# A change to a kernel

A Trainium2 kernel in Tile. Each change is traced through the code before it is run; then its result is given, and at the end why.

## The inputs

From the reference program:

~~~python
D_MODEL = 1024
BATCH = 1
SEQ = 1024
DEPTH = 1
A_HEADS = D_MODEL // 128
A_HEAD_DIM = 64
A_WIDTH = A_HEADS * A_HEAD_DIM
A_PATTERNS = ((128, 1), (512, 4), (2048, 16))
BLK = 128
NEG = -1e30
B_HEADS = D_MODEL // 256
B_EXPAND = 128
B_HEAD_V = 128
B_WIDTH_K = B_HEADS * B_EXPAND
B_WIDTH = B_HEADS * B_HEAD_V
B_CHUNK = 64
FFN_HIDDEN = ((8 * D_MODEL // 3 + 255) // 256) * 256
PLE_DIM = 256
EPS = 1e-6
IN_SIZES = (A_WIDTH, A_WIDTH, A_WIDTH,
            B_WIDTH_K, B_WIDTH_K, B_WIDTH, B_WIDTH,
            D_MODEL, D_MODEL)
IN_TOTAL = sum(IN_SIZES)
IN_SPLITS = [int(s) for s in np.cumsum(IN_SIZES)[:-1]]
kernel_name = "hybrid_dilated_attn_hgrn2_gated_merge"
_first_inputs = setup_inputs
_narrow_inputs = setup_inputs
_drawn_inputs = setup_inputs
def setup_inputs(seed: int = 0) -> dict:
    key = jax.random.key(seed)
    ks = jax.random.split(key, 20)
    nrm = lambda k, shape, fan_in: jax.random.normal(k, shape, jnp.float32) * (fan_in ** -0.5)
    gain = lambda k, shape: 1.0 + 0.01 * jax.random.normal(k, shape, jnp.float32)
    return {
        "x": jax.random.normal(ks[0], (BATCH, SEQ, D_MODEL), jnp.float32),
        "p": jax.random.normal(ks[1], (DEPTH, BATCH, SEQ, PLE_DIM), jnp.float32),
        "norm_mix": gain(ks[2], (DEPTH, D_MODEL)),
        "w_in": nrm(ks[3], (DEPTH, D_MODEL, IN_TOTAL), D_MODEL),
        "hg_lb": 0.1 * jax.random.normal(ks[4], (DEPTH + 1, B_WIDTH_K), jnp.float32),
        "hg_norm": gain(ks[5], (DEPTH, B_HEAD_V)),
        "w_a_up": nrm(ks[6], (DEPTH, A_WIDTH, D_MODEL), A_WIDTH),
        "w_b_up": nrm(ks[7], (DEPTH, B_WIDTH, D_MODEL), B_WIDTH),
        "w_out": nrm(ks[8], (DEPTH, D_MODEL, D_MODEL), D_MODEL),
        "norm_ffn": gain(ks[9], (DEPTH, D_MODEL)),
        "w_gu": nrm(ks[10], (DEPTH, D_MODEL, 2 * FFN_HIDDEN), D_MODEL),
        "w_down": nrm(ks[11], (DEPTH, FFN_HIDDEN, D_MODEL), FFN_HIDDEN),
        "norm_ple": gain(ks[12], (DEPTH, D_MODEL)),
        "w_pe": nrm(ks[13], (DEPTH, PLE_DIM, D_MODEL), PLE_DIM),
        "w_pg": nrm(ks[14], (DEPTH, D_MODEL, D_MODEL), D_MODEL),
        "norm_final": gain(ks[15], (D_MODEL,)),
    }
def setup_inputs(seed=0):
    import zlib
    import numpy as np
    out = dict(_first_inputs(seed))
    spreads = {}
    factors = {}
    for name, (base, spread) in spreads.items():
        noise = np.random.default_rng([zlib.crc32(name.encode()), seed]).standard_normal(out[name].shape)
        drawn = base * np.exp(spread * noise) if base else spread * noise
        out[name] = __import__('jax').numpy.asarray(drawn.astype(out[name].dtype))
    for name, factor in factors.items():
        out[name] = (out[name] * factor).astype(out[name].dtype)
    return out
def setup_inputs(seed=0):
    out = dict(_narrow_inputs(seed))
    wider = {'norm_mix': 8.82, 'hg_norm': 12.0, 'norm_ffn': 9.75, 'norm_ple': 12.0, 'norm_final': 6.44}
    for name, times in wider.items():
        mean = out[name].mean()
        out[name] = (mean + times * (out[name] - mean)).astype(out[name].dtype)
    return out
def setup_inputs(seed=0):
    import zlib
    import numpy as np
    out = dict(_drawn_inputs(seed))
    spreads = {}
    factors = {'norm_ple': 3.035}
    for name, (base, spread) in spreads.items():
        noise = np.random.default_rng([zlib.crc32(name.encode()), seed]).standard_normal(out[name].shape)
        drawn = base * np.exp(spread * noise) if base else spread * noise
        out[name] = __import__('jax').numpy.asarray(drawn.astype(out[name].dtype))
    for name, factor in factors.items():
        out[name] = (out[name] * factor).astype(out[name].dtype)
    return out
~~~

## The kernel

This version passes the check below. Parts that the changes do not touch are left out, as marked.

~~~python
import math
from collections import deque
from contextlib import ExitStack
from itertools import chain, islice
import numpy as np
import concourse.bass as bass
import concourse.tile as tile
from concourse import mybir
from concourse._compat import with_exitstack
F32 = mybir.dt.float32
F32R = mybir.dt.float32r
U8 = mybir.dt.uint8
AF = mybir.ActivationFunctionType
ALU = mybir.AluOpType
PSUM = bass.MemoryType.PSUM
DRAM = bass.MemoryType.DRAM
P = 128
S = 1024
D = 1024
KD = D // P
NTOK = S // P
AW = 512
NPAIR = 4
HB = 4
FH = 2816
NF = FH // P
ORDER = (1, 5, 7, 2, 3, 4, 6)
DOWN_ORDER = (1, 5, 2, 6, 3, 7, 4)
NH = NF // 2
PARTS = ((0, 4), (4, 4), (8, 3))
WARM = 12
NSTART = 4
LEAD, EVERY = (1, 1), (1, 2)
Y_ROW, Y_PV, Y_START = (0.4, 0.9), (0.6, 0.8), 0.5
SCALE_A, SCALE_B = 0.9, (1.6, 1.3, 1.3, 1.3, 1.0)
EPS = 1e-6
LEVELS = (1, 2, 4, 8, 16, 32, 64)
V_MIX, V_FFN, V_PLE, V_FIN, V_LB0, V_LB1, V_HGN = 0, 8, 16, 24, 32, 36, 40
NVEC = 41
class Ring:
    count = 0
    def __init__(self, pool, tags):
        self.pool, self.tags, self.n = pool, list(tags), 0
    def next(self, shape, dtype, name):
        tag = self.tags[self.n % len(self.tags)]
        self.n += 1
        Ring.count += 1
        return self.pool.tile(list(shape), dtype, tag=tag, name=f"{name}_{Ring.count}")
class Filler:
    def __init__(self):
        self.queue, self.credit = deque(), 0.0
    def add(self, gen):
        self.queue.append(gen)
        return gen
    def step(self):
        gen = self.queue[0]
        try:
            return next(gen)
        except StopIteration:
            self.queue.popleft()
            return 0.0
    def run(self, us):
        self.credit += us
        while self.queue and self.credit > 0:
            self.credit -= self.step()
        if not self.queue:
            self.credit = 0.0
    def finish(self, gen=None):
        while self.queue if gen is None else gen in self.queue:
            self.step()
    def along(self, steps, scale):
        for us in steps:
            self.run(us * scale)
def drain(gen):
    for _ in gen:
        pass
def beside(steps, prep):
    for us in steps:
        next(prep, None)
        yield us
    drain(prep)
@with_exitstack
def block_kernel(ctx: ExitStack, tc: tile.TileContext, a: dict, out: bass.AP):
    nc = tc.nc
    pe, dve, act, pool = nc.tensor, nc.vector, nc.scalar, nc.gpsimd
    cp = ctx.enter_context(tc.tile_pool(name="cp", bufs=1))
    sm = ctx.enter_context(tc.tile_pool(name="sm", bufs=8))
    sb = ctx.enter_context(tc.tile_pool(name="sb", bufs=1))
    ps = ctx.enter_context(tc.tile_pool(name="ps", bufs=1, space=PSUM))
    dr = ctx.enter_context(tc.tile_pool(name="dr", bufs=1, space=DRAM))
    def ring(ids):
        return Ring(sb, [f"s{i}" for i in ids])
    def half_ring(ids):
        return Ring(sb, [f"h{i}" for i in ids])
    def pring(*tags):
        return Ring(ps, tags)
    ident = cp.tile([P, P], F32, name="ident")
    ones = cp.tile([P, P], F32, name="ones")
    lmask = cp.tile([P, len(LEVELS), P // 2], U8, name="lmask")
    vec = cp.tile([P, NVEC], F32, name="vec")
    eps = cp.tile([P, 1], F32, name="eps")
    ones_r = cp.tile([P, P], F32R, name="ones_r")
# ... lines 103 to 105 left out
    def f32(t):
        return t.bitcast(F32)
    RAW, HI, LO = ring(range(0, 3)), ring(range(3, 6)), ring([8, 6, 7])
    def weight(src, shape, hi_ring=None, lo_ring=None):
        raw = RAW.next(shape, F32, "wr")
        nc.sync.dma_start(raw, src)
        hi = (hi_ring or HI).next(shape, F32R, "wh")
        lo = (lo_ring or LO).next(shape, F32R, "wl")
        pool.tensor_scalar(hi, raw, 1.0, 0.0, ALU.mult, ALU.add)
        dve.tensor_sub(lo, raw, f32(hi))
        return hi, lo
    def weight_parts(src, shape):
        raw, hi, lo = RAW.next(shape, F32, "wr"), HI.next(shape, F32R, "wh"), LO.next(shape, F32R, "wl")
        def part(j):
            ks = slice(4 * j, 4 * j + 4)
            nc.sync.dma_start(raw[:, ks], src[:, ks])
            pool.tensor_scalar(hi[:, ks], raw[:, ks], 1.0, 0.0, ALU.mult, ALU.add)
            dve.tensor_sub(lo[:, ks], raw[:, ks], f32(hi)[:, ks])
        return (hi, lo), part
    def gemm_steps(dst, w, x, c0, n, ks, first=True, last=True):
        hi, lo = w
        for k in ks:
            xh, xl = x[k]
            pe.matmul(dst, hi[:, k, :], xh[:, c0 : c0 + n], start=first and k == ks[0], stop=False)
            pe.matmul(dst, hi[:, k, :], xl[:, c0 : c0 + n], start=False, stop=False)
            pe.matmul(dst, lo[:, k, :], xh[:, c0 : c0 + n], start=False, stop=last and k == ks[-1])
            yield 3 * 0.214 * n / 512
    def gemm(*args, **kw):
        drain(gemm_steps(*args, **kw))
    def newton(y, acc, tmp):
        dve.tensor_mul(tmp, y, y)
        dve.scalar_tensor_tensor(tmp, tmp, -0.5, acc, op0=ALU.mult, op1=ALU.mult)
        dve.scalar_tensor_tensor(y, tmp, 1.5, y, op0=ALU.add, op1=ALU.mult)
    def rstd_rep(dst, sq, bank, inv, t1, t2, first=True):
        pe.matmul(bank, ones, sq, start=first, stop=True)
        act.activation(dst, bank, AF.Abs_reciprocal_sqrt, bias=eps, scale=inv)
        act.activation(t1, bank, AF.Identity, bias=eps, scale=inv)
        newton(dst, t1, t2)
    def split(src, hr, lr):
        h, l = hr.next([P, S], F32R, "h"), lr.next([P, S], F32R, "l")
        act.copy(h, src)
        dve.tensor_sub(l, src, f32(h))
        return h, l
    def split_gain(src, gcol, hi, lo):
        act.activation(hi, src, AF.Identity, scale=vec[:, gcol : gcol + 1])
        dve.scalar_tensor_tensor(lo, src, vec[:, gcol : gcol + 1], f32(hi), op0=ALU.mult, op1=ALU.subtract)
    halves = c0, c1 = slice(0, 512), slice(512, 1024)
    def block(slots, src, eng=dve):
        t = slots.next([P, 2, 512], F32R, "B")
        act.copy(t[:, 0], src)
        eng.tensor_sub(t[:, 1], src, f32(t)[:, 0])
        return t[:, 0], t[:, 1]
    def right_b11(f, i, n, slots):
        return block(slots, f[i][:, c0])
    def right_t1(f, i, n, slots, eng=dve):
        dve.tensor_sub(f[i][:, c0], f[i][:, c1], f[i][:, c0])
        return block(slots, f[i][:, c0], eng)
    def right_t3(f, i, n, slots, eng=dve):
        pool.tensor_sub(f[i][:, c1], f[i + n][:, c1], f[i][:, c1])
        return block(slots, f[i][:, c1], eng)
    def right_b21(f, i, n, slots):
        return block(slots, f[i + n][:, c0])
    def right_b22(f, i, n, slots):
        return block(slots, f[i + n][:, c1])
    def right_t4(f, i, n, slots, t2=None, eng=dve):
        if t2 is None:
            t2 = f[i + n][:, c1]
            pool.tensor_sub(t2, t2, f[i][:, c0])
        dve.tensor_sub(f[i + n][:, c0], f[i + n][:, c0], t2)
        return block(slots, f[i + n][:, c0], eng)
    def right_t2(f, i, n, slots, t2=None, eng=dve):
        return block(slots, f[i + n][:, c1] if t2 is None else t2, eng)
    RIGHT = {1: right_b11, 5: right_t1, 7: right_t3, 2: right_b21, 3: right_b22, 4: right_t4, 6: right_t2}
    def product_part(dst, q, right, more, first, last):
        for k, (bh, bl) in enumerate(right):
            end = last and k == len(right) - 1
            pe.matmul(dst, q[:, 0, k], bh, start=first and not more and k == 0, stop=False, skip_group_check=more)
            pe.matmul(dst, q[:, 0, k], bl, start=False, stop=False, skip_group_check=more)
            pe.matmul(dst, q[:, 1, k], bh, start=False, stop=end, skip_group_check=more)
    def winograd(units, qr, sr, after=()):
# ... lines 186 to 203 left out
        left_gen, ahead, unit_gen = chain(lefts(), after), [], iter(enumerate(units))
        banks = (pring("b0", "b1", "b2", "ov"), pring("pt0", "pt1", "sp"))
        def next_left():
            ahead.extend(islice(left_gen, len(qr.tags) - len(ahead)))
            return ahead.pop(0)
        def product(dst, n, right, more):
            product_part(dst, next_left(), right[:n], more, True, True)
        def unit(right, tr):
            i, (_, _, n) = next(unit_gen)
            if i % 2 == 0:
                b1, b2, b3, b4 = (banks[0].next([P, 512], F32, "u") for _ in range(4))
            else:
                b1, b2 = (banks[1].next([P, 512], F32, "u") for _ in range(2))
                b34 = banks[1].next([P, 2, 512], F32, "u")
                b3, b4 = b34[:, 0], b34[:, 1]
            m, v = tr.next([P, 2, 512], F32, "m"), tr.next([P, 2, 512], F32, "v")
            bank = {1: b1, 2: b1, 3: b4, 4: b3, 5: b4, 6: b2, 7: b3}
            kept = {1: m[:, 0], 5: m[:, 1]}
            m57, u = v[:, 0], v[:, 1]
            for j in ORDER:
                product(bank[j], n, right[j], j in (2, 3, 4))
                if j in kept:
                    act.copy(kept[j], bank[j])
                if j == 7:
                    dve.tensor_add(m57, b3, kept[5])
                if j == 6:
                    dve.tensor_add(u, b2, kept[1])
                yield j, {2: b1, 3: b4, 4: b3, 7: m57, 6: u}.get(j)
        return unit, next_left
    H = ring(range(9, 25))
    SQ = ring([48])
    MS = pring("pt0", "pt1")
    TMP = ring([37, 38])
    w_s0, part_0 = weight_parts(a["w_in"][20], [P, KD, P])
    w_s1, part_1 = weight_parts(a["w_in"][21], [P, KD, P])
    XR, SQT = ring(range(25, 33)), ring(range(33, 37))
# ... lines 240 to 242 left out
    scratch = cp.tile([P, 1], F32, name="scratch")
    act.activation(scratch, eps, AF.Square)
    warm = MS.next([P, 512], F32, "warm")
    for _ in range(WARM):
# ... lines 247 to 250 left out
        for c, cs in enumerate(halves if k == 0 else [slice(0, S)]):
# ... lines 252 to 270 left out
    rs = ring([46]).next([P, S], F32, "rs")
    t1, t2 = TMP.next([P, S], F32, "t"), TMP.next([P, S], F32, "t")
    for c in range(2):
        cs = slice(c * 512, c * 512 + 512)
        rstd_rep(rs[:, cs], sqs[:, cs], MS.next([P, 512], F32, "ms"), 1.0 / D, t1[:, cs], t2[:, cs])
    MM = pring("b0", "b1", "b2", "sp", "ov")
    QK, VR, PT = ring(range(25, 34)), ring([39, 37, 38, 40, 36, 2, 5, 7]), ring([45, 48])
    PR = (ring([34, 35]), ring(range(41, 45)))
    EV, OT = half_ring([0, 1, 2]), half_ring([3])
    ya_dram = dr.tile([NPAIR, P, S], F32, name="ya_dram")
    yb_dram = dr.tile([HB, P, S], F32, name="yb_dram")
    sg_dram = dr.tile([16, P, S], F32, name="sg_dram")
    qk_dram = dr.tile([2 * NPAIR, P, S], F32, name="qk_dram")
    hg_dram = {n: dr.tile([HB, P, S], F32, name=f"hg{n}_dram") for n in "fkqg"}
    def proj_chunk(dst, w, c):
        cs = slice(c * 512, c * 512 + 512)
        b = MM.next([P, 512], F32, "mm")
        yield from gemm_steps(b, w, xg, c * 512, 512, range(KD))
        dve.tensor_mul(dst, b, rs[:, cs])
# ... lines 290 to 294 left out
        for cs in halves:
# ... lines 296 to 305 left out
    def nat_gemm(b, wts, t):
        ts_ = slice(t * P, (t + 1) * P)
        for k in range(KD):
            hi, lo = wts[k // 4]
            xh, xl = xg[k]
            pe.matmul(b, xh[:, ts_], hi[:, k % 4, :], start=(k == 0), stop=False)
            pe.matmul(b, xh[:, ts_], lo[:, k % 4, :], start=False, stop=False)
            pe.matmul(b, xl[:, ts_], hi[:, k % 4, :], start=False, stop=(k == KD - 1))
            yield 3 * 0.107
    def v_gemm(half, vs):
        wts = [weight(a["w_v"][half, j], [P, 4, 256]) for j in range(2)]
        for t in range(NTOK):
# ... lines 318 to 328 left out
    def gate_row(j):
        return (j % 2) * 8 + j // 2
    def gate_gemm(j, w=None):
        w = w or weight(a["w_in"][20 + j], [P, KD, P])
        for c in range(2):
            ev = EV.next([P, 512], F32, "gt")
            yield from proj_chunk(ev, w, c)
            nc.sync.dma_start(sg_dram[gate_row(j)][:, c * 512 : c * 512 + 512], ev)
    SEG = {1: (256,), 2: (256,), 3: (384,), 4: (512,), 5: (512, 256), 6: (512, 256), 7: (512, 384), 8: (512, 512)}
    def attend_rows(g, qkh, rows):
        q, kh, kl = qkh
        pr2 = None
        for i in range(4 * g, 4 * g + 4):
            n = (i + 1) * P
            sp = ps.tile([P, S], F32, tag="sp", name=f"sp{Ring.count}")
# ... lines 344 to 356 left out
            m = sm.tile([P, 1], F32, tag="m", name="m")
            den = sm.tile([P, 1], F32, tag="den", name="den")
            rd = sm.tile([P, 1], F32, tag="rd", name="rd")
# ... lines 360 to 368 left out
    def attend_values(p, h, g, rows, vs):
        hh = (2 * p + h) % 4
        s_, o_ = slice(64 * h, 64 * h + 64), slice(64 - 64 * h, 128 - 64 * h)
        ov = ps.tile([P, 512], F32, tag="ov", name=f"ov{p}{h}{g}")
        nj = 4 * g + 4
        def pv(j, c0, pth):
            lv = vs[j // 2][:, j % 2, hh].rearrange("p a d -> p (a d)")
            pe.matmul(ov[:, c0:], lv, pth[:, 0, c0:], start=(j == 0), stop=False)
            pe.matmul(ov[:, c0:], lv, pth[:, 1, c0:], start=False, stop=(j == nj - 1))
        behind = None
        for j in range(nj):
            i0 = max(0, j - 4 * g)
            pt = ps.tile([P, 512], F32, tag=f"pt{j % 2}", name=f"pt{p}{h}{g}{j}")
# ... lines 382 to 397 left out
    def together(values, rows, lead, every):
        yield from islice(rows, lead)
        for n, us in enumerate(values):
            yield us
            if n % every == every - 1:
                yield from islice(rows, 1)
        yield from rows
    HP = pring("sp", "pt0", "pt1", "ov")
    VN = ring([39, 37, 38, 40])
    FR, QR, GR, KR = ring([25, 29]), ring([26, 30]), ring([27, 28]), ring([33, 34])
    GS, AR = ring([31, 32]), ring([41, 7])
    QD, KN, ST = ring([42, 43]), ring([44]), ring([45])
    N1, N2, N3 = ring([48]), ring([47]), ring([36])
    def ib_gemm(half, vn):
        wts = [weight(a["w_ib"][half, j], [P, 4, 256]) for j in range(2)]
        vn += [VN.next([P, 4, 256], F32, "vn") for _ in range(2)]
        for t in range(NTOK):
            b = MM.next([P, 512], F32, "mm")[:, :256]
            yield from nat_gemm(b, wts, t)
            act.activation(vn[t // 4][:, t % 4, :], b, AF.Identity, scale=rn[:, t : t + 1])
    def hg_parts(hd):
        res = {n: r.next([P, S], F32, n) for n, r in (("f", FR), ("k", KR), ("q", QR), ("g", GR))}
        for n, t in res.items():
            nc.sync.dma_start(t, hg_dram[n][hd])
        return res
# ... lines 423 to 428 left out
        at, last = 0, f
# ... lines 430 to 437 left out
    def double(hl, res):
        view = lambda t: t.rearrange("p (n two h) -> p n two h", two=2, h=hl)
        whole = res["whole"][hl].rearrange("p (n two) -> p n two", two=2)
        kv, qv = view(res["k"]), view(res["qd"])
        eng = pool if hl == LEVELS[-1] else dve
        for t, half in ((kv, 0), (qv, 1)):
            by = whole[:, :, 1 - half : 2 - half]
            eng.tensor_mul(t[:, :, half, :], t[:, :, half, :], by if hl == 1 else by.to_broadcast([P, S // (2 * hl), hl]))
# ... lines 446 to 504 left out
        t1, t2 = N1.next([P, S], F32, "t1"), N2.next([P, S], F32, "t2")
# ... lines 506 to 523 left out
    lb, oml = cp.tile([P, HB], F32, name="lb"), cp.tile([P, HB], F32, name="oml")
    e0, e1 = cp.tile([P, HB], F32, name="e0"), cp.tile([P, HB], F32, name="e1")
# ... lines 526 to 535 left out
    TB = ([33, 34, 35, 36], [41, 42, 43, 44], [25, 29, 45, 48], [26, 30, 27, 31])
    right = {j: [] for j in (5, 7, 4, 6)}
    right[1], right[2], right[3] = (
        [(h[:, cs], l[:, cs]) for h, l in xg[k0 : k0 + 4]] for k0, cs in ((0, c0), (4, c0), (4, c1))
    )
# ... lines 541 to 545 left out
        for j, slot in zip((5, 7, 4, 6), TB[i]):
# ... lines 547 to 552 left out
    proj_unit, _ = winograd([(a["w_in"][i], a["w_in"][j], 4) for i, j in units], ring(range(3, 8)), ring([28, 32]))
    TG, EO = ring([37, 38, 39]), ring([40, 47, 8])
    def proj_dst(j):
        if j < 8:
            return qk_dram[j]
        return hg_dram["fg"[j % 2]][j // 2 - 4] if j < 16 else hg_dram["q"][j - 16]
    rn = cp.tile([P, NTOK], F32, name="rn")
    for tiles in units:
        done = dict(proj_unit(right, TG))
        e0, e1 = (EO.next([P, S], F32, "pj") for _ in range(2))
        dve.tensor_add(e0[:, c1], done[3], done[6])
        dve.tensor_add(e1[:, c0], done[4], done[6])
        pool.tensor_add(e1[:, c1], done[7], done[6])
        if tiles[0] < 8:
            dve.scalar_tensor_tensor(e0[:, c0], done[2], -0.125, rs[:, c0], op0=ALU.mult, op1=ALU.mult)
            dve.scalar_tensor_tensor(e0[:, c1], e0[:, c1], -0.125, rs[:, c1], op0=ALU.mult, op1=ALU.mult)
        else:
            dve.tensor_mul(e0[:, c0], done[2], rs[:, c0])
            dve.tensor_mul(e0[:, c1], e0[:, c1], rs[:, c1])
        pool.tensor_mul(e1, e1, rs)
        if 8 <= tiles[0] < 16:
            hd = tiles[0] // 2 - 4
# ... lines 575 to 590 left out
    MA, YA = ring(range(17, 25)), ring(range(9, 17))
    ya, ma = [], []
    def gates_a(d0):
        for d in range(d0, d0 + 4):
            ma.append(MA.next([P, S], F32, "ma"))
            nc.sync.dma_start(ma[d], sg_dram[d])
        for m in ma[d0:]:
            act.activation(m, m, AF.Sigmoid)
    def ya_parts():
        for j in range(NPAIR):
            yr = RAW.next([P, S], F32, "yr")
            nc.sync.dma_start(yr, ya_dram[j])
            ya.append(split(yr, YA, YA))
        yield 0.0
    def merge_a(d):
        w = weight(a["w_up"][d][:, :4], [P, 4, P])
        if d % 4 == 0:
            gates_a(d)
        m = ma[d]
        for c, cs in enumerate(halves):
            b = MM.next([P, 512], F32, "mm")
            yield from gemm_steps(b, w, ya, c * 512, 512, range(4))
            dve.tensor_mul(m[:, cs], b, m[:, cs])
    fill = Filler()
    gates = iter(range(NSTART, 16))
    def add_gates(n=None):
        for j in islice(gates, n):
            fill.add(gate_gemm(j))
# ... lines 619 to 621 left out
    MM = pring("b0", "b1", "b2")
    NB = ring([47]).next([P, S], F32, "nb")
    nc.sync.dma_start(NB, a["nb"])
    drain(v_gemm(0, vs[0]))
    RAW, HI, LO = ring([0, 1]), ring([3, 4]), ring([8, 6])
# ... lines 627 to 631 left out
    for (p, h, g), after in zip(groups, groups[1:] + [None]):
# ... lines 633 to 644 left out
        next_rows, ahead = [], iter(())
# ... lines 646 to 652 left out
    RAW, HI, LO = ring([0, 1, 2]), ring([3, 4, 5]), ring([8, 6])
    def overlapped(hd):
        front = chain(hg_start(hg[hd]) if hd else (), hg_scores(hg[hd])) if hd < HB else iter(())
        if hd:
            for us in hg_output(hd - 1, vn[(hd - 1) // 2], **hg[hd - 1]):
                yield us
                yield from islice(front, 1)
        if hd + 1 < HB:
            hg.append(hg_parts(hd + 1))
        yield from front
# ... lines 663 to 671 left out
    MM = pring("b0", "b1", "b2", "sp", "pt0", "pt1", "ov")
    def mm():
        return MM.next([P, 512], F32, "mm")
    LO = ring([8, 6, 7])
    YB, SG, MH = ring([27, 33, 37, 39, 31, 32, 43, 44]), ring([35, 36, 34, 40]), ring(range(9, 25))
    yb, mx, later = [], [], []
    def split_half(src, hl, cs):
        act.copy(hl[0][:, cs], src[:, cs])
        dve.tensor_sub(hl[1][:, cs], src[:, cs], f32(hl[0])[:, cs])
# ... lines 681 to 690 left out
        for cs in halves:
# ... lines 692 to 700 left out
    x1_dram = dr.tile([KD, P, S], F32, name="x1_dram")
    act_dram = dr.tile([NF, P, S], F32, name="act_dram")
    def pair(r, name):
        return [r.next([P, 512], F32, name) for _ in range(2)]
    def square(d, c, x, sums, sq_ring, eng):
        if d == 0:
            act.activation(sums[c], x, AF.Square)
        else:
            sq = sq_ring.next([P, 512], F32, "sq")
            act.activation(sq, x, AF.Square)
            eng.tensor_add(sums[c], sums[c], sq)
    def token_scale(rs, sums, tmps):
        for c in range(2):
            rstd_rep(rs[c], sums[c], mm(), 1.0 / D, tmps[0], tmps[1])
    RS = dict(zip(ORDER, [list(range(j, j + 4)) for j in (35, 39, 43, 9, 13, 17, 21)]))
    SUMS, RS2 = half_ring([0, 1]), half_ring([2, 3])
    XS, XG = ring([25, 26]), ring(range(27, 35))
    SLOTS = {j: ring(r) for j, r in RS.items()}
    sums = pair(SUMS, "sums")
    xs, right = [None] * KD, {j: [] for j in ORDER}
    for d in (0, 4, 1, 5, 2, 6, 3, 7):
# ... lines 722 to 728 left out
        for b, cs in zip(bs, halves):
# ... lines 730 to 733 left out
        xs[d] = g
        for c, cs in enumerate(halves):
            act.activation(g[:, cs], x[:, cs], AF.Identity, scale=vec[:, V_FFN + d : V_FFN + d + 1])
        for j in ORDER[:2] if d < 4 else ORDER[2:3]:
            right[j].append(RIGHT[j](xs, d % 4, 4, SLOTS[j]))
        if d >= 4:
            f = xs[d - 4]
            pool.tensor_sub(f[:, c0], g[:, c1], f[:, c0])
        for c, cs in enumerate(halves):
            square(d, c, x[:, cs], sums, RS2, pool)
    for j in ORDER[3:]:
        t2 = [(xs[i][:, c0],) if j in (4, 6) else () for i in range(4)]
        right[j] = [RIGHT[j](xs, i, 4, SLOTS[j], *t2[i]) for i in range(4)]
    first_dram = dr.tile([NH, P, 2, 512], F32, name="first_dram")
    second_dram = dr.tile([NH, P, 2, 512], F32, name="second_dram")
    t_dram = {j: dr.tile([NH, P, 512], F32, name=f"t{j}_dram") for j in (5, 7, 4, 6)}
    down_src = {1: first_dram[:, :, 0], 2: second_dram[:, :, 0], 3: second_dram[:, :, 1]}
    down_src.update({j: t for j, t in t_dram.items()})
    S_SLOTS = [ring([i]) for i in range(16, 22)]
    def down_lefts():
        need = {1: ((0, 0),), 5: ((1, 0), (1, 1)), 2: ((0, 1),), 6: ((0, 0),), 3: ((0, 1),), 7: ((0, 0), (1, 0)), 4: ((1, 1),)}
        sums = {}
        for j in DOWN_ORDER:
            for d in range(4):
                for p, (k0, n) in enumerate(PARTS):
                    raw = RAW.next([P, 2, n, P], F32, "w")
                    for i, (row, half) in enumerate(need[j]):
                        nc.sync.dma_start(raw[:, i], a[f"w_dn{p}"][d + 4 * row, half])
                    x, src = raw[:, 0], raw[:, 0]
                    if j == 5:
                        if p == 0:
                            sums[d, 0] = S_SLOTS[d].next([P, 2, n, P], F32, "s")
                        if p == 2 and d % 2 == 0:
                            sums[d, 2] = S_SLOTS[4 + d // 2].next([P, 2, n, P], F32, "s")
                    if j in (5, 6, 3):
                        src = sums[d - d % 2, 2][:, d % 2] if p == 2 else sums[d, 0][:, p]
                        if j == 5:
                            dve.tensor_add(src, x, raw[:, 1])
                        elif j == 6:
                            dve.tensor_sub(src, src, x)
                        else:
                            dve.tensor_sub(src, x, src)
                    if j == 7:
                        dve.tensor_sub(src, x, raw[:, 1])
                    q = QR.next([P, 2, n, P], F32R, "q")
                    act.copy(q[:, 0], src)
                    dve.tensor_sub(q[:, 1], src, f32(q)[:, 0])
                    yield q
    T, QR = ring([29, 30, 31, 34, 8]), ring(range(3, 8))
    ffn_unit, next_left = winograd(
        [(a["w_gu"][2 * ft], a["w_gu"][2 * ft + 1], 4) for ft in range(NF)], QR, ring([47, 48]), down_lefts()
    )
    BT, TT, TH = ring([25, 26]), ring([27]), half_ring([0, 1])
    DOWN_SLOTS = ring([28, 32, 33] + RS[1] + RS[5]), ring(RS[7] + RS[2] + RS[3][:3])
    STAGE = ring([26, 27])
    def down_rights(n, right):
        for i0 in range(0, NH, 2):
            m = min(2, NH - i0)
            t = STAGE.next([P, 2, 512], F32, "st")
            nc.sync.dma_start(t[:, :m], down_src[DOWN_ORDER[n]][i0 : i0 + m].rearrange("i p t -> p i t"))
            for i in range(m):
                right.append(block(DOWN_SLOTS[n % 2], t[:, i]))
                yield
    rs, down_right = None, {n: [] for n in range(len(DOWN_ORDER))}
    for ft in range(NF):
        done = {}
        if ft == NF - 1:
            ahead = down_rights(0, down_right[0])
        for j, r in ffn_unit(right, T):
            done[j] = r
            if ft == NF - 1:
                for _ in islice(ahead, {1: 6, 5: 5}.get(j, 0)):
                    pass
            if j == 2 and rs is not None:
                gs = T.next([P, S], F32, "gs")
                dve.tensor_mul(gs[:, c0], r, rs[0])
                act.activation(gs[:, c0], gs[:, c0], AF.Silu)
        if rs is None:
            rs = pair(RS2, "rs")
            t = ring([33]).next([P, 2, 512], F32, "t")
            token_scale(rs, sums, [t[:, 0], t[:, 1]])
            gs = T.next([P, S], F32, "gs")
            dve.tensor_mul(gs[:, c0], done[2], rs[0])
            act.activation(gs[:, c0], gs[:, c0], AF.Silu)
        us = T.next([P, S], F32, "us")
        if ft >= NH:
            bt = BT.next([P, 2, 512], F32, "bt")
            nc.sync.dma_start(bt[:, 0], first_dram[ft - NH, :, 1])
            nc.sync.dma_start(bt[:, 1], t_dram[5][ft - NH])
        dve.tensor_add(gs[:, c1], done[3], done[6])
        dve.tensor_mul(gs[:, c1], gs[:, c1], rs[1])
        act.activation(gs[:, c1], gs[:, c1], AF.Silu)
        dve.tensor_add(us[:, c0], done[4], done[6])
        pool.tensor_add(us[:, c1], done[7], done[6])
        dve.tensor_mul(us[:, c0], us[:, c0], gs[:, c0])
        dve.tensor_mul(us[:, c1], us[:, c1], gs[:, c1])
        halves_of = us.rearrange("p (c t) -> p c t", c=2)
# ... lines 831 to 845 left out
    XA, KEEP, OUT = ring([29, 30, 31, 34, 16, 17, 18, 19]), [ring([22, 23]), ring([24, 25])], ring([8, 48])
    xa, sums, x3 = {}, pair(SUMS, "sums"), {}
    SQ2 = ring([47])
    X3 = ring(RS[7] + RS[2] + [13, 14, 15, 20, 21, 24, 25, 26])
    def bank_set(n):
        if n == 0:
            return [ps.tile([P, 512], F32, tag=t, name=f"dn{t}{Ring.count}") for t in ("b0", "b1", "b2", "ov")]
        two = ps.tile([P, 2, 512], F32, tag="sp", name=f"dnsp{Ring.count}")
        one = [ps.tile([P, 512], F32, tag=t, name=f"dn{t}{Ring.count}") for t in ("pt0", "pt1")]
        return [*one, two[:, 0], two[:, 1]]
    def kept_tiles(r, name):
        pairs = [r.next([P, 2, 512], F32, name) for _ in range(2)]
        return [pairs[d // 2][:, d % 2] for d in range(4)]
    def residual(i):
        xa[i] = XA.next([P, S], F32, "xa")
        nc.sync.dma_start(xa[i], x1_dram[i])
        return xa[i]
    def next_norm(i, c):
        if i not in x3:
            x3[i] = X3.next([P, S], F32R, "xh"), X3.next([P, S], F32R, "xl")
        x, cs = xa[i][:, halves[c]], halves[c]
        split_gain(x, V_PLE + i, x3[i][0][:, cs], x3[i][1][:, cs])
        square(i, c, x, sums, SQ2, pool)
    def down_result(j, d, b):
        if j == 1:
            act.copy(u[d], b)
        if j == 5:
            act.copy(m57[d], b)
        if j == 2:
            t = OUT.next([P, 512], F32, "t")
            x = residual(d)
            dve.tensor_mul(t, b, rs[0])
            dve.tensor_add(x[:, c0], x[:, c0], t)
        if j == 6:
            dve.tensor_add(u[d], b, u[d])
        if j == 3:
            t = OUT.next([P, 512], F32, "t")
            dve.tensor_add(t, b, u[d])
            dve.tensor_mul(t, t, rs[1])
            dve.tensor_add(xa[d][:, c1], xa[d][:, c1], t)
        if j == 7:
            t, x = OUT.next([P, 512], F32, "t"), residual(d + 4)
            dve.tensor_add(m57[d], b, m57[d])
            dve.tensor_add(t, m57[d], u[d])
            dve.tensor_mul(t, t, rs[1])
            dve.tensor_add(x[:, c1], x[:, c1], t)
            dve.tensor_mul(u[d], u[d], rs[0])
            pool.tensor_add(x[:, c0], x[:, c0], u[d])
        if j == 4:
            t, x = OUT.next([P, 512], F32, "t"), xa[d + 4]
            dve.tensor_mul(t, b, rs[0])
            dve.tensor_add(x[:, c0], x[:, c0], t)
    u, m57 = kept_tiles(KEEP[0], "u"), kept_tiles(KEEP[1], "m57")
    banks = {}
    for n, j in enumerate(DOWN_ORDER):
# ... lines 901 to 903 left out
        ahead = down_rights(n + 1, down_right[n + 1]) if n + 1 < len(DOWN_ORDER) else iter(())
        for d in range(4):
# ... lines 906 to 908 left out
            for _ in islice(ahead, 3):
                pass
            if j == 4:
                for c in range(2):
                    next_norm(d, c)
                next_norm(d + 4, 1)
    for d in range(4):
        next_norm(d + 4, 0)
    x3 = [x3[i] for i in range(KD)]
    PX, PW = ring([41, 23, 47, 48]), ring([38, 42, 28, 7])
    WH, WL = ring([3, 4, 33, 35]), ring([5, 6, 36, 37])
    RF, T4 = ring([27, 22]), ring([8, 32, 39, 40])
# ... lines 921 to 926 left out
    rs = None
    sumf, rf = RF.next([P, S], F32, "sumf"), RF.next([P, S], F32, "rf")
    def ple(d, w, c0, n):
        nonlocal rs
        cs = slice(c0, c0 + n)
        b = mm()[:, :n]
        gemm(b, w, x3, c0, n, range(KD))
        if rs is None:
            rs = pair(RS2, "rs3")
            token_scale(rs, sums, [T4.next([P, 512], F32, "t") for _ in range(2)])
        hi, lo = wpe[d // 4]
        o = (d % 4) * P
        b2 = mm()[:, :n]
        gemm(b2, (hi[:, :, o : o + P], lo[:, :, o : o + P]), px, c0, n, range(2))
        t = T4.next([P, 512], F32, "t")[:, :n]
        dve.tensor_mul(t, b, rs[c0 // 512][:, c0 % 512 : c0 % 512 + n])
        act.activation(t, t, AF.Sigmoid)
        if d == KD - 1 and c0 + n == S:
            act.activation(scratch, t[:, :1], AF.Abs_reciprocal_sqrt)
            g, t = t, T4.next([P, 512], F32, "t")[:, :n]
        else:
            g = t
        dve.tensor_mul(t, b2, g)
        x = xa[d][:, cs]
        dve.tensor_add(x, x, t)
        if d == 0:
            act.activation(sumf[:, cs], x, AF.Square)
        else:
            if d == KD - 1 and c0 + n == S:
                dve.tensor_mul(t, x, x)
            else:
                act.activation(t, x, AF.Square)
            if d < KD - 1:
                pool.tensor_add(sumf[:, cs], sumf[:, cs], t)
        act.activation(x, x, AF.Identity, scale=vec[:, V_FIN + d : V_FIN + d + 1])
        return t
    OS = ring([25, 26])
    later = []
    def finish(c0, n, t, last):
        cs = slice(c0, c0 + n)
        t1, t2 = (T4.next([P, 512], F32, "t")[:, :n] for _ in range(2))
# ... lines 968 to 977 left out
        def scaled(d):
            x = xa[d][:, cs]
            (pool if d % 2 else dve).tensor_mul(x, x, rf[:, cs])
            nc.sync.dma_start(out[d][:, cs], x)
        later.extend((scaled, d) for d in range(KD))
    for d in range(4):
        w = weight(a["w_pg"][d], [P, KD, P], WH, WL)
        for cs in halves:
            ple(d, w, cs.start, 512)
    wpg = [weight(a["w_pg"][d], [P, KD, P], WH, WL) for d in range(4, KD)]
    T4 = ring([8, 32, 39, 40, 38, 42, 0, 1, 2])
    for c0, n in ((0, 512), (512, 256), (768, 256)):
# ... lines 990 to 1006 left out
        right = np.arange(P).reshape(-1, 2, h)[:, 1].reshape(1, -1)
        lm.append((s // (2 * h) == right // (2 * h)) & (s % (2 * h) < h))
    lm = np.stack(lm, 1)
    return nb, lm.astype(np.float32), np.eye(P, dtype=np.float32)
def _tiles(w):
    k, n = w.shape
    return np.ascontiguousarray(w.reshape(k // P, P, n // P, P).transpose(2, 1, 0, 3))
def _strips(w):
    return np.ascontiguousarray(w.reshape(2, 4, P, 2, 256).transpose(3, 0, 2, 1, 4))
# ... lines 1016 to 1039 left out
        "w_pg": _tiles(i["w_pg"][0]),
# ... lines 1041 to 1045 left out
def kernel(**inputs):
# ... lines 1047 to 1050 left out
    args = {
        k: nc.dram_tensor(k, v.shape, mybir.dt.from_np(v.dtype), kind="ExternalInput").ap() for k, v in arrays.items()
    }
    o = nc.dram_tensor("outT", (KD, P, S), F32, kind="ExternalOutput").ap()
# ... lines 1055 to 1060 left out
~~~

## The check

Each version is built for the chip and then run in the instruction-level simulator with its race detector on. The run must end, and the outputs must be finite and agree with the reference within bounds. A version can fail by a data race, a semaphore race, a deadlock, NaN or inf, wrong values, a read of memory that it has not written, or a refusal by the build. The simulator fills memory that was never written with NaN and refuses most reads of bytes that still belong to an earlier tile. Tile gives a tile its slot at its first write; tiles of one tag take their slots in the order in which the code first writes them, while other ready work may be reordered; a deadlock over slots is found when the kernel is built.

## Change 1, to the kernel above

~~~diff
--- before.py
+++ after.py
@@ -24,7 +24,7 @@
 HB = 4
 FH = 2816
 NF = FH // P
-ORDER = (1, 5, 7, 2, 3, 4, 6)
+ORDER = (1, 2, 6, 7, 5, 3, 4)
 DOWN_ORDER = (1, 5, 2, 6, 3, 7, 4)
 NH = NF // 2
 PARTS = ((0, 4), (4, 4), (8, 3))
@@ -208,7 +208,7 @@
             return ahead.pop(0)
         def product(dst, n, right, more):
             product_part(dst, next_left(), right[:n], more, True, True)
-        def unit(right, tr):
+        def unit(right, tr, dst):
             i, (_, _, n) = next(unit_gen)
             if i % 2 == 0:
                 b1, b2, b3, b4 = (banks[0].next([P, 512], F32, "u") for _ in range(4))
@@ -216,19 +216,16 @@
                 b1, b2 = (banks[1].next([P, 512], F32, "u") for _ in range(2))
                 b34 = banks[1].next([P, 2, 512], F32, "u")
                 b3, b4 = b34[:, 0], b34[:, 1]
-            m, v = tr.next([P, 2, 512], F32, "m"), tr.next([P, 2, 512], F32, "v")
-            bank = {1: b1, 2: b1, 3: b4, 4: b3, 5: b4, 6: b2, 7: b3}
-            kept = {1: m[:, 0], 5: m[:, 1]}
-            m57, u = v[:, 0], v[:, 1]
+            m = tr.next([P, 2, 512], F32, "m")
+            bank = {1: b1, 6: b1, 5: b1, 2: b2, 3: b3, 7: b4, 4: b4}
+            kept = {1: m[:, 0], 6: m[:, 1], 5: m[:, 0]}
             for j in ORDER:
-                product(bank[j], n, right[j], j in (2, 3, 4))
+                product(bank[j], n, right[j], j in (6, 5, 4))
                 if j in kept:
-                    act.copy(kept[j], bank[j])
-                if j == 7:
-                    dve.tensor_add(m57, b3, kept[5])
-                if j == 6:
-                    dve.tensor_add(u, b2, kept[1])
-                yield j, {2: b1, 3: b4, 4: b3, 7: m57, 6: u}.get(j)
+                    act.copy(kept[j], b1)
+                if j in dst:
+                    dve.tensor_add(dst[j], b4 if j == 5 else bank[j], kept[6 if j == 4 else 5])
+                yield j
         return unit, next_left
     H = ring(range(9, 25))
     SQ = ring([48])
@@ -558,17 +555,14 @@
         return hg_dram["fg"[j % 2]][j // 2 - 4] if j < 16 else hg_dram["q"][j - 16]
     rn = cp.tile([P, NTOK], F32, name="rn")
     for tiles in units:
-        done = dict(proj_unit(right, TG))
         e0, e1 = (EO.next([P, S], F32, "pj") for _ in range(2))
-        dve.tensor_add(e0[:, c1], done[3], done[6])
-        dve.tensor_add(e1[:, c0], done[4], done[6])
-        pool.tensor_add(e1[:, c1], done[7], done[6])
-        if tiles[0] < 8:
-            dve.scalar_tensor_tensor(e0[:, c0], done[2], -0.125, rs[:, c0], op0=ALU.mult, op1=ALU.mult)
-            dve.scalar_tensor_tensor(e0[:, c1], e0[:, c1], -0.125, rs[:, c1], op0=ALU.mult, op1=ALU.mult)
-        else:
-            dve.tensor_mul(e0[:, c0], done[2], rs[:, c0])
-            dve.tensor_mul(e0[:, c1], e0[:, c1], rs[:, c1])
+        for j in proj_unit(right, TG, {2: e0[:, c0], 3: e0[:, c1], 4: e1[:, c0], 5: e1[:, c1]}):
+            if j in (2, 3):
+                e = e0[:, halves[j - 2]]
+                if tiles[0] < 8:
+                    dve.scalar_tensor_tensor(e, e, -0.125, rs[:, halves[j - 2]], op0=ALU.mult, op1=ALU.mult)
+                else:
+                    dve.tensor_mul(e, e, rs[:, halves[j - 2]])
         pool.tensor_mul(e1, e1, rs)
         if 8 <= tiles[0] < 16:
             hd = tiles[0] // 2 - 4
@@ -734,47 +728,61 @@
         xs[d] = g
         for c, cs in enumerate(halves):
             act.activation(g[:, cs], x[:, cs], AF.Identity, scale=vec[:, V_FFN + d : V_FFN + d + 1])
-        for j in ORDER[:2] if d < 4 else ORDER[2:3]:
+        for j in (1, 5) if d < 4 else (2,):
             right[j].append(RIGHT[j](xs, d % 4, 4, SLOTS[j]))
         if d >= 4:
             f = xs[d - 4]
             pool.tensor_sub(f[:, c0], g[:, c1], f[:, c0])
+            right[6].append(RIGHT[6](xs, d - 4, 4, SLOTS[6], f[:, c0]))
+            right[7].append(RIGHT[7](xs, d - 4, 4, SLOTS[7]))
         for c, cs in enumerate(halves):
             square(d, c, x[:, cs], sums, RS2, pool)
-    for j in ORDER[3:]:
-        t2 = [(xs[i][:, c0],) if j in (4, 6) else () for i in range(4)]
-        right[j] = [RIGHT[j](xs, i, 4, SLOTS[j], *t2[i]) for i in range(4)]
+    right[3] = [RIGHT[3](xs, i, 4, SLOTS[3]) for i in range(4)]
+    right[4] = [RIGHT[4](xs, i, 4, SLOTS[4], xs[i][:, c0]) for i in range(4)]
     first_dram = dr.tile([NH, P, 2, 512], F32, name="first_dram")
     second_dram = dr.tile([NH, P, 2, 512], F32, name="second_dram")
     t_dram = {j: dr.tile([NH, P, 512], F32, name=f"t{j}_dram") for j in (5, 7, 4, 6)}
     down_src = {1: first_dram[:, :, 0], 2: second_dram[:, :, 0], 3: second_dram[:, :, 1]}
     down_src.update({j: t for j, t in t_dram.items()})
+    left_dram = {j: [dr.tile([4, P, n, P], F32, name=f"s{j}_{p}_dram") for p, (_, n) in enumerate(PARTS)] for j in (5, 7)}
+    LS = ring([28, 32])
+    def down_sums():
+        for d in range(4):
+            for p, (_, n) in enumerate(PARTS):
+                for j in (5, 7):
+                    raw = LS.next([P, 2, n, P], F32, "ls")
+                    other = (d + 4, 1) if j == 5 else (d, 0)
+                    nc.sync.dma_start(raw[:, 0], a[f"w_dn{p}"][other])
+                    nc.sync.dma_start(raw[:, 1], a[f"w_dn{p}"][d + 4, 0])
+                    (dve.tensor_add if j == 5 else dve.tensor_sub)(raw[:, 0], raw[:, 0], raw[:, 1])
+                    nc.sync.dma_start(left_dram[j][p][d], raw[:, 0])
+                    yield
     S_SLOTS = [ring([i]) for i in range(16, 22)]
     def down_lefts():
-        need = {1: ((0, 0),), 5: ((1, 0), (1, 1)), 2: ((0, 1),), 6: ((0, 0),), 3: ((0, 1),), 7: ((0, 0), (1, 0)), 4: ((1, 1),)}
+        need = {1: (0, 0), 2: (0, 1), 6: (0, 0), 3: (0, 1), 4: (1, 1)}
         sums = {}
         for j in DOWN_ORDER:
             for d in range(4):
                 for p, (k0, n) in enumerate(PARTS):
                     raw = RAW.next([P, 2, n, P], F32, "w")
-                    for i, (row, half) in enumerate(need[j]):
-                        nc.sync.dma_start(raw[:, i], a[f"w_dn{p}"][d + 4 * row, half])
-                    x, src = raw[:, 0], raw[:, 0]
-                    if j == 5:
+                    src = x = raw[:, 0]
+                    if j in need:
+                        row, half = need[j]
+                        nc.sync.dma_start(x, a[f"w_dn{p}"][d + 4 * row, half])
+                    else:
+                        nc.sync.dma_start(x, left_dram[j][p][d])
+                    if j == 6:
+                        nc.sync.dma_start(raw[:, 1], left_dram[5][p][d])
                         if p == 0:
-                            sums[d, 0] = S_SLOTS[d].next([P, 2, n, P], F32, "s")
+                            sums[d, 0] = S_SLOTS[d].next([P, 2, 4, P], F32, "s")
                         if p == 2 and d % 2 == 0:
                             sums[d, 2] = S_SLOTS[4 + d // 2].next([P, 2, n, P], F32, "s")
-                    if j in (5, 6, 3):
+                    if j in (6, 3):
                         src = sums[d - d % 2, 2][:, d % 2] if p == 2 else sums[d, 0][:, p]
-                        if j == 5:
-                            dve.tensor_add(src, x, raw[:, 1])
-                        elif j == 6:
-                            dve.tensor_sub(src, src, x)
+                        if j == 6:
+                            dve.tensor_sub(src, raw[:, 1], x)
                         else:
                             dve.tensor_sub(src, x, src)
-                    if j == 7:
-                        dve.tensor_sub(src, x, raw[:, 1])
                     q = QR.next([P, 2, n, P], F32R, "q")
                     act.copy(q[:, 0], src)
                     dve.tensor_sub(q[:, 1], src, f32(q)[:, 0])
@@ -784,7 +792,7 @@
         [(a["w_gu"][2 * ft], a["w_gu"][2 * ft + 1], 4) for ft in range(NF)], QR, ring([47, 48]), down_lefts()
     )
     BT, TT, TH = ring([25, 26]), ring([27]), half_ring([0, 1])
-    DOWN_SLOTS = ring([28, 32, 33] + RS[1] + RS[5]), ring(RS[7] + RS[2] + RS[3][:3])
+    DOWN_SLOTS = ring([28, 32, 33] + RS[1] + RS[2]), ring(RS[6] + RS[7] + RS[5][:3])
     STAGE = ring([26, 27])
     def down_rights(n, right):
         for i0 in range(0, NH, 2):
@@ -795,36 +803,34 @@
                 right.append(block(DOWN_SLOTS[n % 2], t[:, i]))
                 yield
     rs, down_right = None, {n: [] for n in range(len(DOWN_ORDER))}
+    to_sum = down_sums()
     for ft in range(NF):
-        done = {}
+        gs, us = T.next([P, S], F32, "gs"), T.next([P, S], F32, "us")
         if ft == NF - 1:
             ahead = down_rights(0, down_right[0])
-        for j, r in ffn_unit(right, T):
-            done[j] = r
+        def gate(c):
+            g = gs[:, halves[c]]
+            dve.tensor_mul(g, g, rs[c])
+            act.activation(g, g, AF.Silu)
+        for j in ffn_unit(right, T, {2: gs[:, c0], 3: gs[:, c1], 4: us[:, c0], 5: us[:, c1]}):
             if ft == NF - 1:
-                for _ in islice(ahead, {1: 6, 5: 5}.get(j, 0)):
+                for _ in islice(ahead, {1: 7, 2: 4}.get(j, 0)):
                     pass
-            if j == 2 and rs is not None:
-                gs = T.next([P, S], F32, "gs")
-                dve.tensor_mul(gs[:, c0], r, rs[0])
-                act.activation(gs[:, c0], gs[:, c0], AF.Silu)
+            if j in (2, 3) and rs is not None:
+                gate(j - 2)
         if rs is None:
             rs = pair(RS2, "rs")
             t = ring([33]).next([P, 2, 512], F32, "t")
             token_scale(rs, sums, [t[:, 0], t[:, 1]])
-            gs = T.next([P, S], F32, "gs")
-            dve.tensor_mul(gs[:, c0], done[2], rs[0])
-            act.activation(gs[:, c0], gs[:, c0], AF.Silu)
-        us = T.next([P, S], F32, "us")
+            gate(0)
+            gate(1)
+        if 0 < ft < NF - 2:
+            for _ in islice(to_sum, 1 + (ft % 3 == 0)):
+                pass
         if ft >= NH:
             bt = BT.next([P, 2, 512], F32, "bt")
             nc.sync.dma_start(bt[:, 0], first_dram[ft - NH, :, 1])
             nc.sync.dma_start(bt[:, 1], t_dram[5][ft - NH])
-        dve.tensor_add(gs[:, c1], done[3], done[6])
-        dve.tensor_mul(gs[:, c1], gs[:, c1], rs[1])
-        act.activation(gs[:, c1], gs[:, c1], AF.Silu)
-        dve.tensor_add(us[:, c0], done[4], done[6])
-        pool.tensor_add(us[:, c1], done[7], done[6])
         dve.tensor_mul(us[:, c0], us[:, c0], gs[:, c0])
         dve.tensor_mul(us[:, c1], us[:, c1], gs[:, c1])
         halves_of = us.rearrange("p (c t) -> p c t", c=2)
@@ -843,10 +849,14 @@
             nc.sync.dma_start(t_dram[6][i], t23[:, 0])
             nc.sync.dma_start(t_dram[4][i], t4)
             nc.sync.dma_start(t_dram[7][i], t23[:, 1])
-    XA, KEEP, OUT = ring([29, 30, 31, 34, 16, 17, 18, 19]), [ring([22, 23]), ring([24, 25])], ring([8, 48])
+    XA, KEEP, OUT = ring([29, 30, 31, 34, 16, 17, 18, 19]), [ring([22, 23]), ring([24, 25])], ring([8])
     xa, sums, x3 = {}, pair(SUMS, "sums"), {}
-    SQ2 = ring([47])
-    X3 = ring(RS[7] + RS[2] + [13, 14, 15, 20, 21, 24, 25, 26])
+    X3 = ring(RS[6] + RS[7] + [13, 14, 15, 20, 21, 24, 25, 26])
+    temps, squares = OUT.next([P, 2, 512], F32, "t"), ring([47]).next([P, 2, 512], F32, "sq")
+    turn = {"t": 0, "sq": 0}
+    def temp():
+        turn["t"] += 1
+        return temps[:, turn["t"] % 2]
     def bank_set(n):
         if n == 0:
             return [ps.tile([P, 512], F32, tag=t, name=f"dn{t}{Ring.count}") for t in ("b0", "b1", "b2", "ov")]
@@ -865,36 +875,43 @@
             x3[i] = X3.next([P, S], F32R, "xh"), X3.next([P, S], F32R, "xl")
         x, cs = xa[i][:, halves[c]], halves[c]
         split_gain(x, V_PLE + i, x3[i][0][:, cs], x3[i][1][:, cs])
-        square(i, c, x, sums, SQ2, pool)
+    def add_square(i, c, eng):
+        x = xa[i][:, halves[c]]
+        if i == 0:
+            act.activation(sums[c], x, AF.Square)
+        else:
+            turn["sq"] += 1
+            sq = squares[:, turn["sq"] % 2]
+            act.activation(sq, x, AF.Square)
+            eng.tensor_add(sums[c], sums[c], sq)
     def down_result(j, d, b):
         if j == 1:
             act.copy(u[d], b)
         if j == 5:
             act.copy(m57[d], b)
         if j == 2:
-            t = OUT.next([P, 512], F32, "t")
-            x = residual(d)
+            t, x = temp(), residual(d)
             dve.tensor_mul(t, b, rs[0])
             dve.tensor_add(x[:, c0], x[:, c0], t)
         if j == 6:
             dve.tensor_add(u[d], b, u[d])
         if j == 3:
-            t = OUT.next([P, 512], F32, "t")
+            t = temp()
             dve.tensor_add(t, b, u[d])
             dve.tensor_mul(t, t, rs[1])
             dve.tensor_add(xa[d][:, c1], xa[d][:, c1], t)
         if j == 7:
-            t, x = OUT.next([P, 512], F32, "t"), residual(d + 4)
+            t, x = temp(), residual(d + 4)
             dve.tensor_add(m57[d], b, m57[d])
             dve.tensor_add(t, m57[d], u[d])
             dve.tensor_mul(t, t, rs[1])
             dve.tensor_add(x[:, c1], x[:, c1], t)
-            dve.tensor_mul(u[d], u[d], rs[0])
-            pool.tensor_add(x[:, c0], x[:, c0], u[d])
         if j == 4:
-            t, x = OUT.next([P, 512], F32, "t"), xa[d + 4]
-            dve.tensor_mul(t, b, rs[0])
+            t, x = temp(), xa[d + 4]
+            dve.tensor_add(t, b, u[d])
+            dve.tensor_mul(t, t, rs[0])
             dve.tensor_add(x[:, c0], x[:, c0], t)
+    WH, WL = ring([48, 40, 42, 3]), ring([27, 41, 5, 7])
     u, m57 = kept_tiles(KEEP[0], "u"), kept_tiles(KEEP[1], "m57")
     banks = {}
     for n, j in enumerate(DOWN_ORDER):
@@ -908,38 +925,43 @@
             down_result(j, d, b[d])
             for _ in islice(ahead, 3):
                 pass
+            if j == 7:
+                for c in range(2):
+                    add_square(d, c, pool)
             if j == 4:
-                for c in range(2):
-                    next_norm(d, c)
+                if d == 1:
+                    w_pg0 = weight(a["w_pg"][0], [P, KD, P], WH, WL)
+                next_norm(d, 1)
                 next_norm(d + 4, 1)
+                add_square(d + 4, 1, dve)
+                next_norm(d, 0)
     for d in range(4):
         next_norm(d + 4, 0)
+        add_square(d + 4, 0, dve)
     x3 = [x3[i] for i in range(KD)]
-    PX, PW = ring([41, 23, 47, 48]), ring([38, 42, 28, 7])
-    WH, WL = ring([3, 4, 33, 35]), ring([5, 6, 36, 37])
-    RF, T4 = ring([27, 22]), ring([8, 32, 39, 40])
+    PX, PW = ring([28, 32, 33, 35]), ring([36, 37, 38, 39])
+    RF, T4 = ring([22, 23]), ring([4, 6, 8, 47])
     px = []
     for k in range(2):
         pr = RAW.next([P, S], F32, "pr")
         nc.sync.dma_start(pr, a["pT"][k])
         px.append(split(pr, PX, PX))
     wpe = [weight(a["w_pe"][j], [P, 2, 512], PW, PW) for j in range(2)]
-    rs = None
+    rs = {}
     sumf, rf = RF.next([P, S], F32, "sumf"), RF.next([P, S], F32, "rf")
     def ple(d, w, c0, n):
-        nonlocal rs
-        cs = slice(c0, c0 + n)
+        cs, c = slice(c0, c0 + n), c0 // 512
         b = mm()[:, :n]
         gemm(b, w, x3, c0, n, range(KD))
-        if rs is None:
-            rs = pair(RS2, "rs3")
-            token_scale(rs, sums, [T4.next([P, 512], F32, "t") for _ in range(2)])
+        if c not in rs:
+            rs[c] = RS2.next([P, 512], F32, "rs3")
+            rstd_rep(rs[c], sums[c], mm(), 1.0 / D, *(T4.next([P, 512], F32, "t") for _ in range(2)))
         hi, lo = wpe[d // 4]
         o = (d % 4) * P
         b2 = mm()[:, :n]
         gemm(b2, (hi[:, :, o : o + P], lo[:, :, o : o + P]), px, c0, n, range(2))
         t = T4.next([P, 512], F32, "t")[:, :n]
-        dve.tensor_mul(t, b, rs[c0 // 512][:, c0 % 512 : c0 % 512 + n])
+        dve.tensor_mul(t, b, rs[c][:, c0 % 512 : c0 % 512 + n])
         act.activation(t, t, AF.Sigmoid)
         if d == KD - 1 and c0 + n == S:
             act.activation(scratch, t[:, :1], AF.Abs_reciprocal_sqrt)
@@ -981,11 +1003,11 @@
             nc.sync.dma_start(out[d][:, cs], x)
         later.extend((scaled, d) for d in range(KD))
     for d in range(4):
-        w = weight(a["w_pg"][d], [P, KD, P], WH, WL)
-        for cs in halves:
+        w = weight(a["w_pg"][d], [P, KD, P], WH, WL) if d else w_pg0
+        for cs in halves[::-1]:
             ple(d, w, cs.start, 512)
     wpg = [weight(a["w_pg"][d], [P, KD, P], WH, WL) for d in range(4, KD)]
-    T4 = ring([8, 32, 39, 40, 38, 42, 0, 1, 2])
+    T4 = ring([4, 6, 8, 47, 36, 37, 0, 1, 2])
     for c0, n in ((0, 512), (512, 256), (768, 256)):
         for d in range(4, KD):
             t = ple(d, wpg[d - 4], c0, n)
~~~

### Trace

1. Inventory, in diff order.
- ORDER becomes (1,2,6,7,5,3,4).
- `unit` takes `dst`, uses one SBUF tile `m`, and remaps banks b1..b4.
- The projection writes straight into `e0`/`e1`.
- The FFN right blocks are built in a new order, with RS derived from the new ORDER.
- `down_sums` adds DRAM tiles and LS on tags s28, s32. `down_lefts` reads them.
- DOWN_SLOTS, X3, XA/OUT, temps and squares change.
- u is held until j=4, and `add_square` is separated out.
- WH, WL, PX, PW, RF and T4 are retagged, and `w_pg0` is prefetched.
- `rs` becomes a dict, and halves are reversed in `ple`.

2. Does the bank algebra still hold?
- j=1: b1=P1, m0=P1. j=2: b2=P2, and `dst[2]` = P2+m0 = P1+P2.
- j=6 accumulates: b1=P1+P6, m1=that. j=7: b4=P7.
- j=5: b1=P1+P6+P5, copied into m0 as `kept[5]`; `dst[5]` = b4+m0 = P7+P1+P6+P5.
- j=3: b3=P3, `dst[3]` = P3+P1+P5+P6.
- j=4: b4=P7+P4, `dst[4]` adds `kept[6]` = m1 = P1+P6.
- The removed lines gave b1=P1+P2, b4=P5+P3 plus u=P6+P1, b3=P7+P4 plus u, and m57+u. All four agree.

3. Accumulation bits. `j in (6, 5, 4)` suppresses start. b1 was started by 1 and b4 by 7, and no other start lands in either bank, since b3 and b4 are separate 2 KiB banks of the sp pair in odd units. The Trainium skill says a start clears only its own bank, so nothing is lost. Copies out of b1 between groups are same-tile accesses, which Tile orders. Each `dve.tensor_add` has one PSUM input and one SBUF input, which is legal, and pool touches no PSUM.

4. m0 is overwritten at j=5 after `dst[2]` read it. That is a write after a read on a tracked tile, so it is ordered.

5. `lefts` is left out and must deliver lefts in ORDER. Whether it precomputes its sums cannot be seen, and no finding is taken from it.

6. T ring: tags 29,30,31,34,8 and three requests per unit (gs, us, m). Tile 0 (gs of ft 0) shares a tag with tile 5 (m of ft 1), and gs of ft 0 is finished by then. us0 pairs with gs2, m0 with us2. At ft 0, `rs is None`, so gates 0 and 1 run after `token_scale`; later units gate at j=2 and 3, after the dst write. Each half is gated once.

7. Projection: EO has three tags, and each unit's e0 and e1 are two tiles of it. e0 is scaled at yields 2 and 3, after its add. `pool.tensor_mul(e1, e1, rs)` follows the loop, when both halves exist.

8. FFN rights: d<4 builds 1, then 5 with T1 in f c0. At d>=4, block 2 reads raw g c0; then f c0 = B22−T1 = T2; block 6 takes `f[:, c0]`; block 7 makes f c1 = B22−B12, with T1 already taken. Afterwards 3 reads g c1, and 4 subtracts T2 from B21 after block 2. The values match the removed code.

9. RS is now 1:35-38, 2:39-42, 6:43-46, 7:9-12, 5:13-16, 3:17-20, 4:21-24. `MH` is `ring(range(9,25))`, and its name and place suggest its tiles feed the matmuls of the same d loop. Can block 5 at d=0, wanting s13, deadlock? If MH lives to d=7, that block waits for the last matmul. What do later d's matmuls need? Weights in RAW/HI/LO, a PSUM bank, and x in 25/26, which is read by `g`, stores and squares. XG has eight tags for eight g tiles, and squares use h2/h3. None waits on block 5: only the in-place f subtractions and blocks 6/7 do, and no printed matmul in the loop reads those. Other ready work may be reordered, so this is a delay without a cycle, given that lines 722-728 hold no such link (they are not shown).

10. `down_sums`: 24 items. ft 1..18 draws 18, plus 6 at multiples of 3, giving 24, so every `left_dram` entry is written by ft 18. The first read is left 13 of the down phase, beyond the five prefetched. j=5 is [d+4,1]+[d+4,0]; j=7 is [d,0]−[d+4,0]; both equal the removed sums. LS n=4 tiles are 2·4·128·4 = 4096 bytes, as large as [P,S]. Tags 28 and 32 go to DOWN_SLOTS only at ft 21.

11. `down_lefts`: j=6 stores raw1−x = S1−A11 into sums, and j=3 computes x−S2. p=1 indexes `sums[d, 0][:, 1]`, which has n=4; p=2 uses its own n=3 pair, created at even d. The order 6 before 3 holds in DOWN_ORDER.

12. DOWN_SLOTS: RS[1]+RS[2] is 35-42; RS[6]+RS[7]+RS[5][:3] is 43-46, 9-15. In the last unit, 7 blocks after j=1 use 28,32,33,35-38, and 4 after j=2 use 39-42. Each is released by products already issued. 7+4=11=NH.

13. Down results: u survives to j=4 in 22/23, and (P7+P4+u)·rs0 replaces the earlier two additions. RF takes 22/23 only after that. `add_square(d, c)` at j=7 comes after c0 (j=2) and c1 (j=3) of d<4. (d+4,1) follows j=7, and (d+4,0) follows the j=4 loop. i=0 initializes both sums first. All eight squares enter each half once.

14. X3 keeps 43-46, 9-12, 13,14,15,20,21,24,25,26. The last down product reads DOWN_SLOTS[0], so these are free; 24/25 (m57) end at j=7, and 20/21 at j=3.

15. `w_pg0` at d=1 of j=4: hi s48, lo s27. 48 held FFN left sums, now finished; 27 held STAGE, fully consumed before n=6. Its RAW tile drains into free slots, so the remaining lefts cannot lock on it. The other hi/lo tags 40,42,3,41,5,7 free up after the last products.

16. PX 28,32,33,35, PW 36-39 and T4 4,6,8,47 are disjoint from each other, from X3 and from WH/WL. temps (8) and squares (47) end before `ple`. The later T4 reuses 36/37, which hold `wpe[0]`, needed only for d<4. `rs[c]` is created at first use of each c, c=1 first, with its sums complete. `finish` is left out.

17. Forecast: nothing followed to the end produces a fault. The riskiest access is block 5 writing s13 while MH may still hold it; the independence of x, g and the banks from that block closes it. The unseen `lefts` order is the remaining uncertainty. A pass is expected.

Verdict before the run: it passes the check (chance of passing: 77 in 100).

### Result

The version passed the check. It also gave the right result on a Trainium2 chip.

## Why change 1 passed

A near version deadlocked:

~~~text
DeadlockException: Deadlock detected!
Tile st_1596_11630 (needed by I-11631, InstDMACopy from kernel.py::801) is waiting for a slot of tag 's27' of pool 'sb' (bufs=1); all of that tag's slots are held by st_1581_11554.
Tile B_1583_11559 (needed by I-11560, InstTensorCopy from kernel.py::155) is waiting for a slot of tag 's16' of pool 'sb' (bufs=1); all of that tag's slots are held by s_1578_11536.
Tile w_1602_11677 (needed by I-11678, InstDMACopy from kernel.py::771) is waiting for a slot of tag 's0' of pool 'sb' (bufs=1); all of that tag's slots are held by w_1591_11606.
[cut]
~~~

From that version to this one:

~~~diff
--- before.py
+++ after.py
@@ -793,5 +793,5 @@
     )
     BT, TT, TH = ring([25, 26]), ring([27]), half_ring([0, 1])
-    DOWN_SLOTS = ring([28, 32, 33] + RS[1] + RS[2]), ring(RS[7] + RS[5] + RS[3][:3])
+    DOWN_SLOTS = ring([28, 32, 33] + RS[1] + RS[2]), ring(RS[6] + RS[7] + RS[5][:3])
     STAGE = ring([26, 27])
     def down_rights(n, right):
@@ -852,5 +852,5 @@
     XA, KEEP, OUT = ring([29, 30, 31, 34, 16, 17, 18, 19]), [ring([22, 23]), ring([24, 25])], ring([8])
     xa, sums, x3 = {}, pair(SUMS, "sums"), {}
-    X3 = ring(RS[7] + RS[5] + [13, 14, 15, 20, 21, 24, 25, 26])
+    X3 = ring(RS[6] + RS[7] + [13, 14, 15, 20, 21, 24, 25, 26])
     temps, squares = OUT.next([P, 2, 512], F32, "t"), ring([47]).next([P, 2, 512], F32, "sq")
     turn = {"t": 0, "sq": 0}
@@ -912,5 +912,5 @@
             dve.tensor_mul(t, t, rs[0])
             dve.tensor_add(x[:, c0], x[:, c0], t)
-    WH, WL = ring([48, 10, 12, 3]), ring([27, 11, 5, 7])
+    WH, WL = ring([48, 40, 42, 3]), ring([27, 41, 5, 7])
     u, m57 = kept_tiles(KEEP[0], "u"), kept_tiles(KEEP[1], "m57")
     banks = {}
@@ -940,5 +940,5 @@
         add_square(d + 4, 0, dve)
     x3 = [x3[i] for i in range(KD)]
-    PX, PW = ring([28, 32, 33, 35]), ring([36, 37, 38, 9])
+    PX, PW = ring([28, 32, 33, 35]), ring([36, 37, 38, 39])
     RF, T4 = ring([22, 23]), ring([4, 6, 8, 47])
     px = []
~~~

The easiest place to break is the second ring of `DOWN_SLOTS`. The new `ORDER` renumbers `RS`: `RS[6]` is 43-46, `RS[7]` is 9-12, `RS[5]` is 13-16 and `RS[3]` is 17-20. `S_SLOTS` meanwhile owns 16-21, and its sums, written for j=6, must live until j=3 reads them.

The passing line `ring(RS[6] + RS[7] + RS[5][:3])` gives 43-46, 9-12 and 13-15, and so stops just short of 16.

The near version's `ring(RS[7] + RS[5] + RS[3][:3])` gives 9-12, 13-16 and 17-19. The message names the clash directly: a `B` tile needs `'s16'`, held by `s_1578_11536`, a sum.

The cycle is likely this. The eighth right-hand block for j=6 waits for s16. The sum leaves s16 only after j=3's `dve.tensor_sub(src, x, src)`. That left lies behind the j=6 products in the five-tag `QR` ring, and those products need the block. The waits on `'s27'` (`STAGE`) and `'s0'` (`RAW`) are likely the backlog.

The message shows one slot per tag (`bufs=1`). The check's own rule decides only which of the two takes s16 first: tiles of one tag are first written in code order. No program was built for the near version.

The trace in hindsight. Step 12 decided it: it listed the second ring as "43-46, 9-15". It counted the first ring's 11 blocks but did not compare the second ring's tags with `S_SLOTS` 16-21, which is the real risk. Step 11 covered the sums' values and shapes, not how long they hold s16. The outcome was therefore right with its main reason missing.

False: step 1, "XA/OUT ... change"; `XA` keeps the same eight tags, and in that line only `OUT` loses 48. Also false: step 12, "Each is released by products already issued"; that holds for 35-42, but 28 and 32 last held the `LS` tiles of `down_sums` and 33 the temporary of `token_scale`, which no product reads.

Steps 5 and 9 rested on left-out lines. The pass settles for the simulator that the lefts suit the new order and that block 5 on s13 does not deadlock; the chip's right result fits both. Step 17 named s13 as riskiest, while the near run failed at s16.

To carry over. When slot lists are derived from an order that a change permutes, write out the new tag numbers and compare them with every fixed ring whose tiles live across the same stages, here `DOWN_SLOTS` against `S_SLOTS`.
